# A change to a kernel

A Trainium2 kernel in raw Bass. Each change is traced through the code before it is run; then its result is given, and at the end why.

## The inputs

From the reference program:

~~~python
D_MODEL = 1024
BATCH = 1
SEQ = 512
DEPTH = 2
N_A_LAYERS = DEPTH // 2
N_B_LAYERS = DEPTH - N_A_LAYERS
HEAD_DIM = 64
ROPE_DIMS = HEAD_DIM // 4
ROPE_THETA = 500000.0
NORM_EPS = 1e-5
Q_BLOCK = 128
DIFF_HEADS = 6
DIFF_V_DIM = 2 * HEAD_DIM
DIFF_QK_WIDTH = DIFF_HEADS * 2 * HEAD_DIM
DIFF_V_WIDTH = DIFF_HEADS * DIFF_V_DIM
MEM_TOKENS = 256
MEM_HEADS = 4
MEM_Q_WIDTH = MEM_HEADS * HEAD_DIM
DIL_GROUPS = ((128, 1), (512, 4), (2048, 16))
DIL_HEADS = 12
DIL_BLOCK = 128
DIL_QK_WIDTH = len(DIL_GROUPS) * DIL_HEADS * HEAD_DIM
A_IN_WIDTH = 2 * DIFF_QK_WIDTH + DIFF_V_WIDTH + MEM_Q_WIDTH
B_IN_WIDTH = DIL_QK_WIDTH + MEM_Q_WIDTH
MIX_OUT_WIDTH = DIFF_V_WIDTH + MEM_Q_WIDTH
PEER_HEADS = 8
PEER_N_KEYS = 128
PEER_N_EXPERTS = PEER_N_KEYS ** 2
PEER_TOPK = 16
PEER_QUERY_DIM = 256
PEER_HALF = PEER_QUERY_DIM // 2
PEER_CHUNK = 128
kernel_name = "hybrid_diffattn_dilated_peer_yoco"
_drawn_inputs = setup_inputs
def setup_inputs(seed: int = 0) -> dict:
    key = jax.random.key(seed)
    ks = jax.random.split(key, 18)
    f32 = jnp.float32
    def nrm(k, shape, scale):
        return jax.random.normal(k, shape, f32) * scale
    def gain(k, shape):
        return 1.0 + 0.02 * jax.random.normal(k, shape, f32)
    D = D_MODEL
    return {
        "x": nrm(ks[0], (BATCH, SEQ, D), 1.0),
        "mem": nrm(ks[1], (BATCH, MEM_TOKENS, D), 1.0),
        "norm_mix": gain(ks[2], (DEPTH, D)),
        "a_w_in": nrm(ks[3], (N_A_LAYERS, D, A_IN_WIDTH), D ** -0.5),
        "a_lambda": nrm(ks[4], (N_A_LAYERS, 4, HEAD_DIM), 0.1),
        "a_subln": gain(ks[5], (N_A_LAYERS, DIFF_V_DIM)),
        "b_w_in": nrm(ks[6], (N_B_LAYERS, D, B_IN_WIDTH), D ** -0.5),
        "norm_mem": gain(ks[7], (DEPTH, D)),
        "w_mem_kv": nrm(ks[8], (DEPTH, D, 2 * MEM_Q_WIDTH), D ** -0.5),
        "w_out": nrm(ks[9], (DEPTH, MIX_OUT_WIDTH, D), MIX_OUT_WIDTH ** -0.5),
        "norm_ffn": gain(ks[10], (DEPTH, D)),
        "peer_wq": nrm(ks[11], (DEPTH, D, PEER_HEADS * PEER_QUERY_DIM), D ** -0.5),
        "peer_keys": nrm(ks[12], (DEPTH, PEER_HEADS, 2, PEER_N_KEYS, PEER_HALF), PEER_HALF ** -0.5),
        "peer_u": nrm(ks[13], (DEPTH, PEER_N_EXPERTS, D), D ** -0.5),
        "peer_v": nrm(ks[14], (DEPTH, PEER_N_EXPERTS, D), PEER_TOPK ** -0.5),
        "shared_norm": gain(ks[15], (D,)),
        "shared_w_kv": nrm(ks[16], (D, 2 * DIL_QK_WIDTH), D ** -0.5),
        "final_norm": gain(ks[17], (D,)),
    }
def setup_inputs(seed=0):
    import zlib
    import numpy as np
    out = dict(_drawn_inputs(seed))
    spreads = {}
    factors = {'a_lambda': 3.219,
     'norm_mem': 7.605,
     'shared_norm': 7.251,
     'final_norm': 8.28,
     'a_subln': 2.968,
     'norm_ffn': 2.975}
    for name, (base, spread) in spreads.items():
        noise = np.random.default_rng([zlib.crc32(name.encode()), seed]).standard_normal(out[name].shape)
        drawn = base * np.exp(spread * noise) if base else spread * noise
        out[name] = jnp.asarray(drawn.astype(out[name].dtype))
    for name, factor in factors.items():
        out[name] = (out[name] * factor).astype(out[name].dtype)
    return out
~~~

## The kernel

This version passes the check below. Parts that the changes do not touch are left out, as marked.

~~~python
import math
from contextlib import ExitStack
import numpy as np
import concourse.bass as bass
from concourse import mybir
F32 = mybir.dt.float32
F32R = mybir.dt.float32r
BF16 = mybir.dt.bfloat16
U32 = mybir.dt.uint32
ALU = mybir.AluOpType
ACT = mybir.ActivationFunctionType
AX = mybir.AxisListType
ds = bass.ds
P = 128
D = 1024
S = 512
M = 256
HD = 64
KC = D // P
TT = S // P
MT = M // P
# ... lines 22 to 33 left out
HEADS = 8
# ... lines 35 to 37 left out
HC = 2
CH = 2 * HC
# ... lines 40 to 57 left out
    def sb(self, name, shape, dt=F32):
        return self.ctx.enter_context(self.nc.sbuf_tensor(f"{self.name}_{name}", shape, dt))
# ... lines 60 to 81 left out
def rstd_stage(nc, name, src, width, out):
    n_src = len(src)
    with Stage(nc, name) as st:
        junk = st.sb("junk", [P, width])
        ssq = st.sb("ssq", [P, n_src])
        squared, meaned, rooted, done = [st.sem(s) for s in ("squared", "meaned", "rooted", "done")]
        with nc.Block() as block:
            @block.vector
            def _(dve):
# ... lines 91 to 96 left out
                dve.tensor_scalar(ssq[:, :], ssq[:, :], 1.0 / width, EPS, ALU.mult, ALU.add).then_inc(meaned, 1)
# ... lines 98 to 104 left out
def turn_stage(nc, name, ident, parts, out, gain):
    out_hi, out_lo = out
    n_part = len(parts)
    with Stage(nc, name) as st:
        rowscaled = any(p[1] is not None for p in parts)
        scaled = st.sb("scaled", [P, n_part, KC * P]) if rowscaled else None
        bank = st.ps("bank", [P, 4, 512])
        rows_ready, turned, hi_ready, moved = [st.sem(s) for s in ("rows_ready", "turned", "hi_ready", "moved")]
        def moves(f):
# ... lines 114 to 116 left out
        with nc.Block() as block:
            @block.tensor
            def _(pe):
                for f in range(KC):
# ... lines 121 to 127 left out
                    last.then_inc(turned, 1)
            @block.scalar
            def _(act):
                for f in range(KC):
                    act.wait_ge(turned, f + 1)
                    for hi, _, fr in moves(f):
                        last = act.activation(hi, fr, ACT.Copy, scale=1.0 if gain(f) is None else gain(f))
                    last.then_inc(hi_ready, 1)
            @block.vector
            def _(dve):
# ... lines 138 to 140 left out
                for f in range(KC):
                    dve.wait_ge(hi_ready, f + 1)
                    for hi, lo, fr in moves(f):
                        last = dve.scalar_tensor_tensor(out=lo, in0=fr, scalar=1.0 if gain(f) is None else gain(f),
                                                        in1=hi.bitcast(F32), op0=ALU.mult, op1=ALU.subtract)
                    last.then_inc(moved, 1)
                dve.wait_ge(moved, KC)
def feature_proj_stage(nc, name, w_dram, first, n_tiles, h, cols, out, rope=None):
    turns = n_tiles // 2
    h_hi, h_lo = h
    with Stage(nc, name) as st:
        w = st.sb("w", [P, 2, KC, P])
        w_hi = st.sb("w_hi", [P, 2, KC, P], F32R)
        w_lo = st.sb("w_lo", [P, 2, KC, P], F32R)
        bank = st.ps("bank", [P, 2, 512])
        w_loaded = [st.sem(f"w_loaded{u}") for u in range(2)]
        hi_ready, lo_ready, summed, bank_free = [
            st.sem(s) for s in ("hi_ready", "lo_ready", "summed", "bank_free")]
        if rope:
            cos, sin, swap = rope
# ... lines 161 to 164 left out
        def flat(t, u):
            return t[:, u, :, :].rearrange("p k f -> p (k f)")
        with nc.Block() as block:
            @block.sync
            def _(sp):
                for u in range(2):
                    sp.dma_start(w[:, u, :, :], w_dram[first + u]).then_inc(w_loaded[u], 16)
                if turns > 1:
                    with sp.Fori(1, turns) as i:
                        for u in range(2):
                            sp.wait_ge(lo_ready, i * 2 + (u - 1))
# ... lines 176 to 178 left out
            def _(act):
                with act.Fori(0, turns) as i:
                    for u in range(2):
                        act.wait_ge(w_loaded[u], i * 16 + 16)
                        act.wait_ge(summed, i * 2 + (u + 1))
                        act.activation(flat(w_hi, u), flat(w, u), ACT.Copy).then_inc(hi_ready, 1)
            @block.gpsimd
            def _(pool):
                with pool.Fori(0, turns) as i:
                    for u in range(2):
                        pool.wait_ge(hi_ready, i * 2 + (u + 1))
                        pool.tensor_tensor(flat(w_lo, u), flat(w, u), flat(w_hi, u).bitcast(F32),
                                           ALU.subtract).then_inc(lo_ready, 1)
            @block.tensor
            def _(pe):
                pe.sem_inc(summed, 2)
                def product(i, u):
                    pe.wait_ge(lo_ready, i * 2 + (u + 1))
                    pe.wait_ge(bank_free, i * 2 + (u + 1))
                    for k in range(KC):
                        for s, (a, b) in enumerate(((w_hi, h_hi), (w_lo, h_hi), (w_hi, h_lo))):
# ... lines 200 to 202 left out
                def swap_product(i, u):
                    pe.wait_ge(sin_ready, i * 2 + (u + 1))
                    pe.wait_ge(rot_done, i * 2 + (u + 1))
                    pe.matmul(rbank[:, u, 0:cols], swap[:, :], tsin[:, u, 0:cols],
# ... lines 207 to 223 left out
            def _(dve):
# ... lines 225 to 227 left out
                def halves(i, u):
                    dve.wait_ge(summed, i * 2 + (u + 3))
                    dve.wait_ge(rot_done, i * 2 + (u + 1))
                    dve.tensor_tensor(tsin[:, u, 0:cols], bank[:, u, 0:cols], sin[:, 0:cols],
                                      ALU.mult).then_inc(sin_ready, 1)
                    dve.tensor_tensor(tcos[:, u, 0:cols], bank[:, u, 0:cols], cos[:, 0:cols],
# ... lines 234 to 256 left out
def token_proj_stage(nc, name, w_dram, first, n_chunks, cw, lhs, out, add=False):
# ... lines 258 to 260 left out
    with Stage(nc, name) as st:
        w = st.sb("w", [P, 2, KC, cw])
        w_hi = st.sb("w_hi", [P, 2, KC, cw], F32R)
        w_lo = st.sb("w_lo", [P, 2, KC, cw], F32R)
        bank = st.ps("bank", [P, 4, 512])
        w_loaded = [st.sem(f"w_loaded{u}") for u in range(2)]
        hi_ready, lo_ready, summed, moved = [st.sem(s) for s in ("hi_ready", "lo_ready", "summed", "moved")]
        def piece(t, c, s):
            return t[:, c % 2, s * KS:(s + 1) * KS, :].rearrange("p k f -> p (k f)")
        with nc.Block() as block:
            @block.sync
            def _(sp):
                for c in range(n_chunks):
                    if c >= 2:
                        sp.wait_ge(lo_ready, (c - 1) * NS)
                    sp.dma_start(w[:, c % 2, :, :], w_dram[first + c]).then_inc(w_loaded[c % 2], 16)
            @block.scalar
            def _(act):
                for c in range(n_chunks):
# ... lines 280 to 282 left out
                    for s in range(NS):
                        act.activation(piece(w_hi, c, s), piece(w, c, s), ACT.Copy).then_inc(hi_ready, 1)
            @block.gpsimd
            def _(pool):
                for c in range(n_chunks):
                    for s in range(NS):
                        pool.wait_ge(hi_ready, c * NS + s + 1)
                        pool.tensor_tensor(piece(w_lo, c, s), piece(w, c, s), piece(w_hi, c, s).bitcast(F32),
                                           ALU.subtract).then_inc(lo_ready, 1)
            @block.tensor
            def _(pe):
                for c in range(n_chunks):
                    for t in range(tiles):
                        n = c * tiles + t
                        if n >= 4:
                            pe.wait_ge(moved, n - 3)
                        for k in range(KC):
                            if t == 0 and k % KS == 0:
                                pe.wait_ge(lo_ready, c * NS + k // KS + 1)
                            for s, (a, b) in enumerate(((0, w_hi), (0, w_lo), (1, w_hi))):
                                mm = pe.matmul(bank[:, n % 4, 0:cw], lhs[t](c, k, a), b[:, c % 2, k, :],
                                               start=(k == 0 and s == 0), stop=(k == KC - 1 and s == 2))
                        mm.then_inc(summed, 1)
            @block.vector
            def _(dve):
                for c in range(n_chunks):
                    for t in range(tiles):
                        n = c * tiles + t
                        dve.wait_ge(summed, n + 1)
                        to = out(t, c)
                        if add:
                            dve.tensor_tensor(to, bank[:, n % 4, 0:cw], to, ALU.add).then_inc(moved, 1)
                        else:
                            dve.tensor_copy(to, bank[:, n % 4, 0:cw]).then_inc(moved, 1)
def attention_stage(nc, name, ident, units, width, vw, neg_lam=None):
    diff = neg_lam is not None
    n_units = len(units)
    with Stage(nc, name) as st:
        e = st.sb("e", [P, 2, 2, 512])
        eT = st.sb("eT", [P, 2, 768 if not diff else 512])
        comb = st.sb("comb", [P, 2, 512]) if diff else None
        stat = st.sb("stat", [P, 2, 8])
        s_ps = st.ps("s_ps", [P, 2, 2, 512])
        t_ps = st.ps("t_ps", [P, 2, 512])
        o_ps = st.ps("o_ps", [P, 2, 512])
        scored, maxed, biased, exped, mixed, turned, t_moved, valued, o_moved, own = [
            st.sem(s) for s in ("scored", "maxed", "biased", "exped", "mixed", "turned", "t_moved",
# ... lines 330 to 335 stand in the diff
                def scores(n):
                    if n >= 2:
                        pe.wait_ge(exped, n - 1)
                    for col, q, k, mask in units[n][0]:
                        b, c0, w = col // 512, col % 512, k.shape[-1]
                        to = s_ps[:, n % 2, b, c0:c0 + w]
                        mm = pe.matmul(to, q, k, start=True, stop=mask is None, skip_group_check=True)
                        if mask is not None:
                            m, off, idb = mask
                            mm = pe.matmul(s_ps[:, n % 2, b, c0 + off:c0 + off + m.shape[-1]], idb, m,
                                           start=False, stop=True, skip_group_check=True)
                    mm.then_inc(scored, 1)
# ... lines 348 to 354 stand in the diff
                            e[:, n % 2, b // 4, (b % 4) * P:(b % 4 + 1) * P]
# ... lines 356 to 362 stand in the diff
                    for b, v in enumerate(blocks):
                        mm = pe.matmul(o_ps[:, n % 2, 0:vw], eT[:, n % 2, b * P:(b + 1) * P], v,
                                       start=(b == 0), stop=(b == len(blocks) - 1))
                    mm.then_inc(valued, 1)
                scores(0)
                for n in range(n_units):
                    if n + 1 < n_units:
                        scores(n + 1)
                    if n:
                        outputs(n - 1)
                    values(n)
                outputs(n_units - 1)
            @block.scalar
            def _(act):
                def move_turned(n):
# ... lines 378 to 386 stand in the diff
                        act.wait_ge(mixed if diff else turned, n - 1)
                    w = n_cols(n)
                    if diff:
                        for p in range(2):
                            ins = act.activation(e[:, n % 2, p, 0:w], s_ps[:, n % 2, p, 0:w], ACT.Exp,
                                                 bias=stat[:, n % 2, 2 + p:3 + p], scale=SCALE,
                                                 accum_out=stat[:, n % 2, 4 + p:5 + p])
                    else:
                        ins = act.activation(
                            e[:, n % 2, :, :].rearrange("p a b -> p (a b)")[:, 0:w],
                            s_ps[:, n % 2, :, :].rearrange("p a b -> p (a b)")[:, 0:w], ACT.Exp,
                            bias=stat[:, n % 2, 2:3], scale=SCALE, accum_out=stat[:, n % 2, 4:5])
                    ins.then_inc(exped, 1)
                    if n:
                        move_turned(n - 1)
                move_turned(n_units - 1)
# ... lines 403 to 408 stand in the diff
                                      ALU.mult).then_inc(o_moved, 1)
                for n in range(n_units):
                    w = n_cols(n)
                    dve.wait_ge(scored, n + 1)
                    if diff:
                        dve.tensor_reduce(stat[:, n % 2, 0:2], s_ps[:, n % 2, :, 0:w], AX.X, ALU.max).then_inc(maxed, 1)
                    else:
                        dve.tensor_reduce(stat[:, n % 2, 0:1],
                                          s_ps[:, n % 2, :, :].rearrange("p a b -> p (a b)")[:, 0:w],
                                          AX.X, ALU.max).then_inc(maxed, 1)
                    dve.wait_ge(maxed, n + 1)
                    k = 2 if diff else 1
                    if n >= 2:
# ... lines 422 to 427 stand in the diff
                    dve.wait_ge(exped, n + 1)
                    step(dve.reciprocal(stat[:, n % 2, 6:6 + k], stat[:, n % 2, 4:4 + k]))
                    if diff:
                        step(dve.scalar_tensor_tensor(out=stat[:, n % 2, 7:8], in0=stat[:, n % 2, 4:5],
                                                      scalar=neg_lam, in1=stat[:, n % 2, 7:8],
                                                      op0=ALU.mult, op1=ALU.mult))
                        if n >= 2:
                            dve.wait_ge(turned, n - 1)
# ... lines 436 to 441 stand in the diff
    with Stage(nc, "lam") as st:
        junk = st.sb("junk", [P, HD])
        dots = st.sb("dots", [P, 2])
        dotted, exped, own = st.sem("dotted"), st.sem("exped"), st.sem("own")
        with nc.Block() as block:
            @block.vector
            def _(dve):
                for n in range(2):
                    dve.tensor_tensor_reduce(junk[:, :], lam_rows[:, 2 * n * HD:(2 * n + 1) * HD],
                                             lam_rows[:, (2 * n + 1) * HD:(2 * n + 2) * HD], 1.0, 0.0,
                                             ALU.mult, ALU.add, dots[:, n:n + 1]).then_inc(dotted, 1)
                    dve.wait_ge(dotted, n + 1)
                dve.wait_ge(exped, 1)
                step = Steps(dve, own)
                step(dve.tensor_tensor(neg_lam, dots[:, 1:2], dots[:, 0:1], ALU.subtract))
                step(dve.tensor_scalar(neg_lam, neg_lam, -LAMBDA_INIT, None, ALU.add))
            @block.scalar
            def _(act):
                act.wait_ge(dotted, 2)
                act.activation(dots[:, :], dots[:, :], ACT.Exp).then_inc(exped, 1)
def subln_stage(nc, o, gain, gain_out):
    with Stage(nc, "subln") as st:
        sq = st.sb("sq", [P, TT, DIFF_HEADS * P])
        ss = st.sb("ss", [P, TT * DIFF_HEADS])
        own, meaned, rooted = st.sem("own"), st.sem("meaned"), st.sem("rooted")
        with nc.Block() as block:
            @block.vector
            def _(dve):
                step = Steps(dve, own)
                view = o[:, :, 0:DIFF_HEADS * P]
                step(dve.tensor_tensor(sq[:, :, :], view, view, ALU.mult))
                for t in range(TT):
                    step.mark(dve.tensor_reduce(ss[:, t * DIFF_HEADS:(t + 1) * DIFF_HEADS],
                                                sq[:, t, :].rearrange("p (h c) -> p h c", c=P), AX.X, ALU.add))
                step(dve.tensor_scalar(gain_out, gain, 1.0 - LAMBDA_INIT, None, ALU.mult))
                dve.tensor_scalar(ss[:, :], ss[:, :], 1.0 / P, EPS, ALU.mult, ALU.add).then_inc(meaned, 1)
                dve.wait_ge(rooted, 1)
                step(dve.reciprocal(ss[:, :], ss[:, :]))
                for t in range(TT):
                    for h in range(DIFF_HEADS):
                        n = t * DIFF_HEADS + h
                        step.mark(dve.tensor_scalar(o[:, t, h * P:(h + 1) * P], o[:, t, h * P:(h + 1) * P],
                                                    ss[:, n:n + 1], None, ALU.mult))
                step.wait()
            @block.scalar
            def _(act):
                act.wait_ge(meaned, 1)
                act.activation(ss[:, :], ss[:, :], ACT.Sqrt).then_inc(rooted, 1)
class Hidden:
    def __init__(self, st, x_hi, x_lo, u_dram, h_dram, first):
        self.x_hi, self.x_lo, self.u_dram, self.h_dram, self.first = x_hi, x_lo, u_dram, h_dram, first
        self.raw = st.sb("u_raw", [P, 2, HC, KC, P])
        self.hi = st.sb("u_hi", [P, 2, HC, KC, P], F32R)
        self.lo = st.sb("u_lo", [P, 2, HC, KC, P], F32R)
        self.h_sb = st.sb("h_sb", [P, 2, HC, S])
        self.h_ps = st.ps("h_ps", [P, HC, 512])
        self.loaded = [st.sem(f"u_loaded{u}") for u in range(2)]
# ... lines 499 to 510 stand in the diff
        sp.wait_ge(self.gelued, m * (2 * HC) + HC * (u + 2))
        sp.dma_start(self.h_dram[ds(m + self.first // 2, 1), :, HC * u:HC * (u + 1), :]
                     .rearrange("o i b t -> (o i) b t"), self.h_sb[:, u, :, :]).then_inc(self.stored[u], 16)
    def stored_all(self, sp, chunks):
        for u in range(2):
            sp.wait_ge(self.stored[u], 16 * (chunks // 2 + 1))
    def prime_scalar(self, act):
        act.sem_inc(self.gelued, HC)
        for u in range(2):
            act.sem_inc(self.stored[u], 16)
# ... lines 521 to 527 stand in the diff
        for b in blocks:
# ... lines 529 to 537 stand in the diff
        steps = [(b, k, s) for b in range(HC) for k in range(KC) for s in range(3)]
# ... lines 539 to 547 stand in the diff
            mm = pe.matmul(self.h_ps[:, b, :], w[:, u, b, k, :], mv[:, k, :], start=(k == 0 and s == 0), stop=last)
            if last:
                mm.then_inc(self.hidden, 1)
def route_stage(nc, name, ident, iota16, keysT, qT, routeT, experts):
    HP = 2 * HEADS
    PER = NK // HC // 2 // TT
    HM = PER // 2
    HK = HEADS * TOPK
    with Stage(nc, name) as st:
        q_tile = st.sb("q_tile", [P, HP, P])
        sc = st.sb("sc", [P, HP, NK])
        rest = st.sb("rest", [P, HP, NK])
        best = st.sb("best", [P, HP, TOPK])
        best_at = st.sb("best_at", [P, HP, TOPK], U32)
        best_f = st.sb("best_f", [P, HP, TOPK])
        cand = sc[:, :, :].rearrange("p (h a) n -> p h (a n)", a=2)
        crest = rest[:, :, :].rearrange("p (h a) n -> p h (a n)", a=2)
        top = st.sb("top", [P, HEADS, TOPK])
        top_at = st.sb("top_at", [P, HEADS, TOPK], U32)
        pos = st.sb("pos", [P, 2, HK], U32)
        pos_f = st.sb("pos_f", [P, 2, HK])
        hit = rest[:, :, :].rearrange("p a (b c) -> p (a b) c", c=TOPK)
        pick = st.sb("pick", [P, 2, HK])
        shifted = st.sb("shifted", [P, HEADS, TOPK])
        gate = st.sb("gate", [P, HEADS, TOPK])
        gsum = st.sb("gsum", [P, HEADS])
        idle = st.sb("idle", [P, 1])
        s_ps = st.ps("s_ps", [P, 4, 512])
        t_ps = st.ps("t_ps", [P, 512])
        q_loaded, scored, moved, own, shift_done, exped, routed, turned, done = [
            st.sem(s) for s in ("q_loaded", "scored", "moved", "own", "shift_done", "exped", "routed",
                                "turned", "done")]
        hid = Hidden(st, *experts, 0)
        with nc.Block() as block:
            @block.sync
            def _(sp):
                def load_q(t):
                    sp.dma_start(q_tile[:, :, :], qT[:, :, ds(t * P, P)]).then_inc(q_loaded, 16)
# ... lines 586 to 593 left out
                sp.dma_start(q_tile[:, :, :], qT[:, :, 0:P]).then_inc(q_loaded, 16)
                for u in range(2):
                    sp.dma_start(hid.raw[:, u, :, :, :], hid.u_dram[u]).then_inc(hid.loaded[u], 16)
# ... lines 597 to 606 left out
            def _(pe):
                hid.prime_tensor(pe)
                with pe.Fori(0, TT) as t:
# ... lines 610 to 620 left out
                    pe.transpose(t_ps[:, 0:P], pick[:, 0, :], ident[:, :])
                    pe.transpose(t_ps[:, P:2 * P], pick[:, 1, :], ident[:, :])
                    pe.transpose(t_ps[:, 2 * P:3 * P], gate[:, :, :].rearrange("p h k -> p (h k)"),
                                 ident[:, :]).then_inc(turned, 1)
            @block.scalar
            def _(act):
                hid.prime_scalar(act)
                act.sem_inc(moved, 1)
                def turn(t, last):
                    act.wait_ge(scored, t + 1)
                    act.wait_ge(done, t + 1)
                    for b in range(4):
                        ins = act.activation(sc[:, 4 * b:4 * b + 4, :].rearrange("p h n -> p (h n)"),
                                             s_ps[:, b, :], ACT.Copy)
# ... lines 635 to 647 left out
            def _(dve):
# ... lines 649 to 653 left out
                def top16(n, val, at, src, left):
# ... lines 655 to 657 left out
                    for r in range(n):
                        step.mark(dve.max_index(at[:, r, 0:8], val[:, r, 0:8], src[:, r, :]))
# ... lines 660 to 664 left out
                    for r in range(n):
                        step.mark(dve.max_index(at[:, r, 8:16], val[:, r, 8:16], left[:, r, :]))
                    settled()
                with dve.Fori(0, TT) as t:
# ... lines 669 to 681 left out
                    dve.tensor_tensor(shifted[:, :, :], top[:, :, :],
                                      top[:, :, 0:1].broadcast_to([P, HEADS, TOPK]),
                                      ALU.subtract).then_inc(shift_done, 1)
                    flat = top_at[:, :, :].rearrange("p h k -> p (h k)")
                    step.mark(dve.tensor_scalar(pos[:, 0, :], flat, 4, None, ALU.logical_shift_right))
                    step(dve.tensor_scalar(pos[:, 1, :], flat, TOPK - 1, None, ALU.bitwise_and))
# ... lines 688 to 705 left out
                    dve.wait_ge(turned, t + 1)
                    dve.tensor_scalar(routeT[:, :, ds(t * P, P)],
                                      t_ps[:, 0:3 * P].rearrange("p (a b) -> p a b", b=P), 1.0, None,
                                      ALU.mult).then_inc(done, 1)
def gate_stage(nc, name, iota_row, routeT, g_dram, experts):
    BATCH = 8
    SLOTS = 2 * BATCH
    PARTS = TB // 4 // 2
    with Stage(nc, name) as st:
# ... lines 715 to 721 left out
        bank = st.ps("bank", [P, 4, 512])
# ... lines 723 to 725 left out
        hid = Hidden(st, *experts, NK // HC // 2)
        with nc.Block() as block:
            @block.vector
            def _(dve):
                step = Steps(dve, own)
                step(dve.tensor_copy(gate_hi[:, :], routeT[:, 2, :]))
                step(dve.tensor_tensor(gate_lo[:, :], routeT[:, 2, :], gate_hi[:, :].bitcast(F32), ALU.subtract))
                wide = [P, BATCH, NK]
                iota = iota_row[:, :].unsqueeze(1).broadcast_to(wide)
                with dve.Fori(0, S // SLOTS) as i:
                    for u in range(2):
                        t = i * SLOTS + u * BATCH
                        at = slice(u * BATCH, (u + 1) * BATCH)
# ... lines 739 to 743 left out
                        dve.tensor_tensor(rows[:, at, :], iota, per_token(routeT[:, 0, ds(t, BATCH)]), ALU.is_equal)
                        dve.wait_ge(equal, i * 2 + (u + 1))
                        dve.tensor_tensor(cols_hi[:, at, :], cols_eq[:, u, :, :],
                                          per_token(gate_hi[:, ds(t, BATCH)].bitcast(F32)), ALU.mult)
                        dve.tensor_tensor(cols_lo[:, at, :], cols_eq[:, u, :, :],
# ... lines 749 to 771 left out
            def _(act):
# ... lines 773 to 776 left out
                def move(pair, b, q):
                    act.wait_ge(multiplied, pair * (2 * TB) + (b * TB + 4 * q + 4 + SLOTS))
                    act.activation(gbuf[b][:, :, 4 * q:4 * q + 4].rearrange("p j t -> p t j"),
                                   bank[:, q % 4, :].rearrange("p (t j) -> p t j", j=NK), ACT.Copy).then_inc(moved, 1)
                def block_of_tokens(pair, b, last):
                    act.wait_ge(stored[b], pair * 16 + 16)
                    for u in range(2):
                        if u == 0 or not last:
                            hid.split_hi(act, pair * 2 + (b + u), (u + 1) % 2)
                        for q in range(PARTS):
                            move(pair, b, u * PARTS + q)
                            if q % (PARTS // HC) == PARTS // HC - 1:
                                b_done = q // (PARTS // HC)
# ... lines 790 to 797 left out
            def _(sp):
# ... lines 799 to 806 left out
                for u in range(2):
                    sp.dma_start(hid.raw[:, u, :, :, :], hid.u_dram[hid.first + u]).then_inc(hid.loaded[u], 16)
# ... lines 809 to 816 left out
def expert_stage(nc, name, v_dram, h_dram, g_dram, x):
    HALF = D // 2
    with Stage(nc, name) as st:
        v_raw = st.sb("v_raw", [P, 2, CH, D])
        v_hi = st.sb("v_hi", [P, 2, CH, D], F32R)
        v_lo = st.sb("v_lo", [P, 2, CH, D], F32R)
        w_raw = st.sb("w_raw", [P, 2, CH, S])
        g_sb = st.sb("g_sb", [P, 2, NTB, CH, TB])
        w_hi = st.sb("w_hi", [P, 2, CH, S], F32R)
        w_lo = st.sb("w_lo", [P, 2, CH, S], F32R)
        bank = st.ps("bank", [P, TT, 2, 512])
        v_loaded, h_loaded, g_loaded = [[st.sem(f"{s}_loaded{c}") for c in range(2)] for s in "vhg"]
        v_hi_ready, v_lo_ready, weighted, w_hi_ready, w_lo_ready, valued, added = [
            st.sem(s) for s in ("v_hi_ready", "v_lo_ready", "weighted", "w_hi_ready", "w_lo_ready",
                                "valued", "added")]
        def flat(t, u):
            return t[:, u, :, :].rearrange("p b d -> p (b d)")
        with nc.Block() as block:
            @block.sync
            def _(sp):
                def load(m, u, wait):
                    if wait:
                        sp.wait_ge(w_lo_ready, m * 2 + (u - 1))
                    sp.dma_start(w_raw[:, u, :, :], h_dram[ds(m * 2 + u, 1)]
                                 .rearrange("o i b t -> (o i) b t")).then_inc(h_loaded[u], 16)
                    sp.dma_start(g_sb[:, u, :, :, :], g_dram[:, 0:NTB, ds((m * 2 + u) * CH, CH), :])\
                        .then_inc(g_loaded[u], 16)
                    if wait:
                        sp.wait_ge(v_lo_ready, m * (2 * CH) + (u - 1) * CH)
                    sp.dma_start(v_raw[:, u, :, :], v_dram[ds(m * 2 + u, 1)]
                                 .rearrange("o i b d -> (o i) b d")).then_inc(v_loaded[u], 16)
                for u in range(2):
                    load(0, u, False)
                with sp.Fori(1, NCH // 2) as m:
                    for u in range(2):
                        load(m, u, True)
            @block.scalar
            def _(act):
# ... lines 855 to 865 stand in the diff
                    for u in range(2):
                        for b in range(CH):
                            pool.wait_ge(v_hi_ready, m * (2 * CH) + (u * CH + b + 1))
                            pool.tensor_tensor(v_lo[:, u, b, :], v_raw[:, u, b, :], v_hi[:, u, b, :].bitcast(F32),
                                               ALU.subtract).then_inc(v_lo_ready, 1)
            @block.vector
            def _(dve):
                with dve.Fori(0, NCH // 2) as m:
                    for u in range(2):
                        dve.wait_ge(h_loaded[u], m * 16 + 16)
                        dve.wait_ge(g_loaded[u], m * 16 + 16)
                        h = w_raw[:, u, :, :].rearrange("p b (n t) -> p b n t", t=TB)
                        dve.tensor_tensor(h, h, g_sb[:, u, :, :, :].rearrange("p n b t -> p b n t"),
                                          ALU.mult).then_inc(weighted, 1)
                        dve.wait_ge(w_hi_ready, m * 2 + (u + 1))
                        dve.tensor_tensor(flat(w_lo, u), flat(w_raw, u), flat(w_hi, u).bitcast(F32),
                                          ALU.subtract).then_inc(w_lo_ready, 1)
                dve.wait_ge(valued, NCH + 2)
                for t in range(TT):
                    to = x[:, t, :]
                    dve.tensor_tensor(to, bank[:, t, :, :].rearrange("p a b -> p (a b)"), to,
                                      ALU.add).then_inc(added, 1)
                dve.wait_ge(added, TT)
            @block.tensor
            def _(pe):
                pe.sem_inc(valued, 2)
                def chunk(m, u, first=False, last=False):
                    pe.wait_ge(w_lo_ready, m * 2 + (u + 1))
                    for b in range(CH):
                        pe.wait_ge(v_lo_ready, m * (2 * CH) + (u * CH + b + 1))
                        for t in range(TT):
                            for s, (w, v) in enumerate(((w_hi, v_hi), (w_hi, v_lo), (w_lo, v_hi))):
                                for half in range(2):
                                    mm = pe.matmul(bank[:, t, half, :], w[:, u, b, t * P:(t + 1) * P],
                                                   v[:, u, b, half * HALF:(half + 1) * HALF],
                                                   start=first and b == 0 and s == 0,
                                                   stop=last and b == CH - 1 and s == 2)
                    mm.then_inc(valued, 1)
# ... lines 904 to 927 left out
def trunk(nc, a, out):
    with ExitStack() as ctx:
        def sb(name, shape, dt=F32):
            return ctx.enter_context(nc.sbuf_tensor(name, shape, dt))
# ... lines 932 to 935 left out
        swap = sb("swap", [P, P])
        cos = sb("cos", [P, S])
        sin = sb("sin", [P, S])
# ... lines 939 to 953 left out
        with Stage(nc, "start") as st:
            wide = st.sb("wide", [P, P])
            lam_rows = st.sb("lam_rows", [P, 4 * HD])
            narrow("first", wide, [
                (x[:, :, :], a["x"][0].rearrange("(t p) d -> p t d", p=P)),
                (ident[:, :], a["c_ident"]), (iota_row[:, :], a["c_iota"]),
                (swap[:, :], a["c_swap"]), (cos[:, :], a["c_cos"]), (sin[:, :], a["c_sin"]),
# ... lines 961 to 973 left out
        def memory_attention(layer, o, q_memT):
            with Stage(nc, f"mem{layer}") as st:
# ... lines 976 to 978 left out
                kT = st.sb("kT", [P, MT, M])
# ... lines 980 to 985 left out
                feature_proj_stage(nc, f"m{layer}k", a[f"w_mem_k{layer}"], 0, 2, mem, M, kT)
                token_proj_stage(nc, f"m{layer}v", a[f"w_mem_v{layer}"], 0, 1, M, token_tiles(mem, MT),
                                 lambda t, c: v[:, t, :])
                units = []
                for h in range(MEM_HEADS):
                    r0 = (h % 2) * HD
                    for t in range(TT):
                        units.append((
                            [(0, q_memT[r0:r0 + HD, h // 2, t * P:(t + 1) * P], kT[r0:r0 + HD, h // 2, :], None)],
                            [v[:, b, h * HD:(h + 1) * HD] for b in range(MT)],
                            o[:, t, D - M + h * HD:D - M + (h + 1) * HD]))
                attention_stage(nc, f"m{layer}a", ident, units, M, HD)
        def mix_out(layer, o, gain, strided):
            with Stage(nc, f"out{layer}") as st:
                oT = pair(st, "oT")
                def columns(t):
                    def at(f):
                        if not strided:
                            return None
                        if f < DIL_HEADS * HD // P:
                            return [p[:, f, t::DIL] for p in oT]
                        return [p[:, f, t * P:(t + 1) * P] for p in oT]
                    return at
                turn_stage(nc, f"o{layer}t", ident, [(o[:, t, :], None, columns(t)) for t in range(TT)], oT, gain)
                token_proj_stage(nc, f"o{layer}w", a[f"w_out{layer}"], 0, 2, 512, token_tiles(oT, TT),
                                 lambda t, c: x[:, t, c * 512:(c + 1) * 512], add=True)
        def peer(layer):
            with Stage(nc, f"peer{layer}") as st:
                routeT = st.sb("routeT", [P, 3, S])
                h = pair(st, "x")
                experts = (h[0], h[1], a[f"u{layer}"], h_dram)
                x_to_h(f"f{layer}", G_FFN0 + layer, h)
                with Stage(nc, f"rt{layer}") as st2:
                    qT = st2.sb("qT", [P, 2 * HEADS, S])
                    keysT = st2.sb("keysT", [P, 2 * HEADS, NK])
                    load_stage(nc, f"p{layer}l", [(keysT[:, :, :], a[f"keys{layer}"])])
                    feature_proj_stage(nc, f"p{layer}q", a[f"w_peer_q{layer}"], 0, 2 * HEADS, h, S, qT)
                    route_stage(nc, f"p{layer}r", ident, iota_row[:, 0:TOPK], keysT, qT, routeT, experts)
                gate_stage(nc, f"p{layer}g", iota_row, routeT, g_dram, experts)
            expert_stage(nc, f"p{layer}e", a[f"v{layer}"], h_dram, g_dram, x)
        with Stage(nc, "layer0") as st:
            o = st.sb("o", [P, TT, D])
# ... lines 1028 to 1041 stand in the diff
                units = []
                for h in range(NA):
                    for t in range(TT):
                        n = (t + 1) * P
                        units.append((
                            [(512 * p, qT[p * HD:(p + 1) * HD, h, t * P:(t + 1) * P],
                              kT[p * HD:(p + 1) * HD, h, 0:n], (causal[:, :], t * P, ident_b[:, :]))
                             for p in range(2)],
                            [v[:, b, h * P:(h + 1) * P] for b in range(t + 1)],
                            o[:, t, h * P:(h + 1) * P], n))
                attention_stage(nc, "aa", ident, units, None, P, neg_lam[:, :])
                subln_stage(nc, o, subln[:, 0:1], subln[:, 1:2])
            memory_attention(0, o, q_memT)
            mix_out(0, o, lambda f: subln[:, 1:2] if f < NA else None, False)
        peer(0)
        with Stage(nc, "layer1") as st:
            q_memT = st.sb("q_memT", [P, MT, S])
            NT = 3 * DIL_HEADS * HD // P
            with Stage(nc, "dil") as st2:
                kT = st2.sb("kT", [P, NT, S])
                v = st2.sb("v", [P, TT, NT * P])
                def value_tiles(h):
                    return [lambda c, k, part, t=t: h[part][:, k, t * P:(t + 1) * P] if c < 2
                            else h[part][:, k, t::DIL] for t in range(TT)]
                with Stage(nc, "kv_in") as st3:
                    h = pair(st3, "h")
                    x_to_h("sh", G_SHARED, h)
                    feature_proj_stage(nc, "sk", a["w_shared_k"], 0, NT, h, S, kT, (cos, sin, swap))
                    token_proj_stage(nc, "sv", a["w_shared_v"], 0, 6, 384, value_tiles(h),
                                     lambda t, c: v[:, t, c * 384:(c + 1) * 384])
                qT = st2.sb("qT", [P, NT, S])
                with Stage(nc, "q_in") as st3:
                    h = pair(st3, "h2")
                    x_to_h("b1", G_MIX1, h, again=True)
                    feature_proj_stage(nc, "bq", a["w_b_feat"], 0, NT, h, S, qT, (cos, sin, swap))
                    feature_proj_stage(nc, "bm", a["w_b_feat"], NT, MT, h, S, q_memT)
                o_dil = st2.sb("o_dil", [P, TT, DIL_HEADS * HD])
                masks = st2.sb("masks", [P, DIL, S + 2 * P], BF16)
# ... lines 1080 to 1082 left out
                units = []
                for h in range(DIL_HEADS):
                    for r in range(DIL):
                        segs, blocks = [], []
                        for g in range(3):
                            f, r0 = (g * DIL_HEADS + h) // 2, (h % 2) * HD
                            q = qT[r0:r0 + HD, f, r::DIL]
                            hv = (g * DIL_HEADS + h) * HD
                            if g == 0:
                                segs.append((0, q, kT[r0:r0 + HD, f, :], (masks[:, r, 0:S], 0, ident_b[:, :])))
                                blocks += [v[:, b, hv:hv + HD] for b in range(TT)]
                            else:
                                col = S + (g - 1) * P
                                segs.append((col, q, kT[r0:r0 + HD, f, r::DIL],
                                             (masks[:, r, col:col + P], 0, ident_b[:, :])))
                                blocks.append(v[:, r, hv:hv + HD])
                        units.append((segs, blocks, o_dil[:, r, h * HD:(h + 1) * HD]))
                attention_stage(nc, "ba", ident, units, S + 2 * P, HD)
# ... lines 1101 to 1110 left out
def shape_constants():
# ... lines 1112 to 1115 left out
    cos = np.ones((P, S), f4)
    sin = np.zeros((P, S), f4)
    swap = np.zeros((P, P), f4)
    for h in range(P // HD):
        for d in range(half):
            lo, hi = h * HD + d, h * HD + half + d
            cos[lo] = cos[hi] = np.cos(ang[:, d])
            sin[lo] = sin[hi] = np.sin(ang[:, d])
            swap[lo, hi] = 1.0
            swap[hi, lo] = -1.0
# ... lines 1126 to 1133 left out
    return {
        "c_ident": np.eye(P, dtype=f4),
        "c_iota": np.tile(np.arange(P, dtype=f4)[None, :], (P, 1)), "c_swap": swap, "c_cos": cos, "c_sin": sin,
        "c_causal": causal.astype(f4), "c_masks": masks,
    }
def layouts(inp):
# ... lines 1140 to 1148 left out
    r = {
# ... lines 1150 to 1155 left out
        "w_a_feat": feat(np.concatenate([a_w[:, 0:2 * dq], a_w[:, 3 * dq:]], axis=1)),
# ... lines 1157 to 1159 left out
    for l in range(2):
# ... lines 1161 to 1165 left out
        r[f"u{l}"] = inp["peer_u"][l].reshape(NK, NK // HC, HC, KC, P).transpose(1, 4, 2, 3, 0)
# ... lines 1167 to 1179 left out
~~~

## The check

Each version is built for the chip and then run in the instruction-level simulator with its race detector on. The run must end, and the outputs must be finite and agree with the reference within bounds. A version can fail by a data race, a semaphore race, a deadlock, NaN or inf, wrong values, a read of memory that it has not written, or a refusal by the build. The simulator fills memory that was never written with NaN and refuses most reads of bytes that still belong to an earlier tile.

## Change 1, to the kernel above

~~~diff
--- before.py
+++ after.py
@@ -330,6 +330,13 @@
                                 "valued", "o_moved", "own")]
         def n_cols(n):
             return units[n][3] if diff else width
+        def movers(n):
+            w = len(units[n][1]) * P
+            cut = w if diff else 4 * P if w > 4 * P else P
+            return cut, w
+        def turned_cols(lo, hi):
+            return t_ps[:, :, :].rearrange("p a b -> p (a b)")[:, lo:hi]
+        moves = 1 if diff else 2
         with nc.Block() as block:
             @block.tensor
             def _(pe):
@@ -348,7 +355,7 @@
                 def values(n):
                     pe.wait_ge(mixed if diff else exped, n + 1)
                     if n >= 1:
-                        pe.wait_ge(t_moved, n)
+                        pe.wait_ge(t_moved, moves * n)
                     blocks = units[n][1]
                     for b in range(len(blocks)):
                         fr = comb[:, n % 2, b * P:(b + 1) * P] if diff else \
@@ -356,7 +363,7 @@
                         mm = pe.transpose(t_ps[:, b // 4, (b % 4) * P:(b % 4 + 1) * P], fr, ident[:, :])
                     mm.then_inc(turned, 1)
                 def outputs(n):
-                    pe.wait_ge(t_moved, n + 1)
+                    pe.wait_ge(t_moved, moves * (n + 1))
                     if n >= 2:
                         pe.wait_ge(o_moved, n - 1)
                     blocks = units[n][1]
@@ -378,9 +385,8 @@
                     act.wait_ge(turned, n + 1)
                     if n >= 2:
                         act.wait_ge(valued, n - 1)
-                    w = len(units[n][1]) * P
-                    act.activation(eT[:, n % 2, 0:w], t_ps[:, :, :].rearrange("p a b -> p (a b)")[:, 0:w],
-                                   ACT.Copy).then_inc(t_moved, 1)
+                    cut = movers(n)[0]
+                    act.activation(eT[:, n % 2, 0:cut], turned_cols(0, cut), ACT.Copy).then_inc(t_moved, 1)
                 for n in range(n_units):
                     act.wait_ge(biased, n + 1)
                     if n >= 2:
@@ -403,6 +409,12 @@
             @block.vector
             def _(dve):
                 step = Steps(dve, own)
+                def move_turned(n):
+                    dve.wait_ge(turned, n + 1)
+                    if n >= 2:
+                        dve.wait_ge(valued, n - 1)
+                    cut, w = movers(n)
+                    dve.tensor_copy(eT[:, n % 2, cut:w], turned_cols(cut, w)).then_inc(t_moved, 1)
                 def finish(n):
                     dve.wait_ge(valued, n + 1)
                     dve.tensor_scalar(units[n][2], o_ps[:, n % 2, 0:vw], stat[:, n % 2, 6:7], None,
@@ -422,6 +434,8 @@
                         dve.wait_ge(exped, n - 1)
                     dve.tensor_scalar(stat[:, n % 2, 2:2 + k], stat[:, n % 2, 0:k], -SCALE, None,
                                       ALU.mult).then_inc(biased, 1)
+                    if n and not diff:
+                        move_turned(n - 1)
                     if n >= 2:
                         finish(n - 2)
                         dve.wait_ge(o_moved, n - 1)
@@ -436,6 +450,8 @@
                         dve.scalar_tensor_tensor(out=comb[:, n % 2, 0:w], in0=e[:, n % 2, 1, 0:w],
                                                  scalar=stat[:, n % 2, 7:8], in1=e[:, n % 2, 0, 0:w],
                                                  op0=ALU.mult, op1=ALU.add).then_inc(mixed, 1)
+                if not diff:
+                    move_turned(n_units - 1)
                 for n in range(max(0, n_units - 2), n_units):
                     finish(n)
 def lambda_stage(nc, lam_rows, neg_lam):
@@ -499,12 +515,11 @@
         self.stored = [st.sem(f"h_stored{u}") for u in range(2)]
         self.hi_ready, self.lo_ready, self.hidden, self.gelued = [
             st.sem(s) for s in ("hi_ready", "lo_ready", "hidden", "gelued")]
-    def flat(self, t, u):
-        return t[:, u, :, :, :].rearrange("p b k i -> p (b k i)")
+    def flat(self, t, u, b):
+        return t[:, u, b, :, :].rearrange("p k i -> p (k i)")
     def load(self, sp, m, u, wait=True):
         if wait:
-            sp.wait_ge(self.hi_ready, m * 2 + (u - 1))
-            sp.wait_ge(self.lo_ready, m * 2 + (u - 1))
+            sp.wait_ge(self.lo_ready, m * (2 * HC) + HC * (u - 1))
         sp.dma_start(self.raw[:, u, :, :, :], self.u_dram[ds(m * 2 + (self.first + u), 1)]
                      .rearrange("o p b k i -> (o p) b k i")).then_inc(self.loaded[u], 16)
     def store(self, sp, m, u):
@@ -521,7 +536,8 @@
     def split_hi(self, act, m, u):
         act.wait_ge(self.loaded[u], m * 16 + 16)
         act.wait_ge(self.hidden, m * (2 * HC) + HC * (u + 1))
-        act.activation(self.flat(self.hi, u), self.flat(self.raw, u), ACT.Copy).then_inc(self.hi_ready, 1)
+        for b in range(HC):
+            act.activation(self.flat(self.hi, u, b), self.flat(self.raw, u, b), ACT.Copy).then_inc(self.hi_ready, 1)
     def gelu(self, act, m, u, blocks=range(HC)):
         if blocks[0] == 0:
             act.wait_ge(self.stored[u], m * 16 + 16)
@@ -529,9 +545,10 @@
             act.wait_ge(self.hidden, m * (2 * HC) + (HC * (u + 2) + b + 1))
             act.activation(self.h_sb[:, u, b, :], self.h_ps[:, b, :], ACT.Gelu).then_inc(self.gelued, 1)
     def split_lo(self, pool, m, u):
-        pool.wait_ge(self.hi_ready, m * 2 + (u + 1))
-        pool.tensor_tensor(self.flat(self.lo, u), self.flat(self.raw, u), self.flat(self.hi, u).bitcast(F32),
-                           ALU.subtract).then_inc(self.lo_ready, 1)
+        for b in range(HC):
+            pool.wait_ge(self.hi_ready, m * (2 * HC) + (HC * u + b + 1))
+            pool.tensor_tensor(self.flat(self.lo, u, b), self.flat(self.raw, u, b),
+                               self.flat(self.hi, u, b).bitcast(F32), ALU.subtract).then_inc(self.lo_ready, 1)
     def prime_tensor(self, pe):
         pe.sem_inc(self.hidden, 2 * HC)
     def product(self, pe, m, u, part, parts):
@@ -539,9 +556,8 @@
         n = len(steps) // parts
         for at in range(part * n, (part + 1) * n):
             b, k, s = steps[at]
-            if at == 0:
-                pe.wait_ge(self.lo_ready, m * 2 + (u + 1))
             if k == 0 and s == 0:
+                pe.wait_ge(self.lo_ready, m * (2 * HC) + (HC * u + b + 1))
                 pe.wait_ge(self.gelued, m * (2 * HC) + (HC * u + b + 1))
             w, mv = ((self.hi, self.x_hi), (self.lo, self.x_hi), (self.hi, self.x_lo))[s]
             last = k == KC - 1 and s == 2
@@ -855,11 +871,11 @@
                 with act.Fori(0, NCH // 2) as m:
                     for u in range(2):
                         act.wait_ge(valued, m * 2 + (u + 1))
+                        act.wait_ge(weighted, m * 2 + (u + 1))
+                        act.activation(flat(w_hi, u), flat(w_raw, u), ACT.Copy).then_inc(w_hi_ready, 1)
                         act.wait_ge(v_loaded[u], m * 16 + 16)
                         for b in range(CH):
                             act.activation(v_hi[:, u, b, :], v_raw[:, u, b, :], ACT.Copy).then_inc(v_hi_ready, 1)
-                        act.wait_ge(weighted, m * 2 + (u + 1))
-                        act.activation(flat(w_hi, u), flat(w_raw, u), ACT.Copy).then_inc(w_hi_ready, 1)
             @block.gpsimd
             def _(pool):
                 with pool.Fori(0, NCH // 2) as m:
@@ -1028,14 +1044,13 @@
             q_memT = st.sb("q_memT", [P, MT, S])
             NA = DIFF_HEADS
             with Stage(nc, "diff") as st2:
-                qT = st2.sb("qT", [P, NA, S])
-                kT = st2.sb("kT", [P, NA, S])
+                qkT = st2.sb("qkT", [P, 2 * NA, S])
+                qT, kT = qkT[:, 0:NA, :], qkT[:, NA:, :]
                 v = st2.sb("v", [P, TT, NA * P])
                 with Stage(nc, "a_in") as st3:
                     h = pair(st3, "h")
                     x_to_h("a0", G_MIX0, h)
-                    feature_proj_stage(nc, "aq", a["w_a_feat"], 0, NA, h, S, qT, (cos, sin, swap))
-                    feature_proj_stage(nc, "ak", a["w_a_feat"], NA, NA, h, S, kT, (cos, sin, swap))
+                    feature_proj_stage(nc, "aqk", a["w_a_feat"], 0, 2 * NA, h, S, qkT, (cos, sin, swap))
                     feature_proj_stage(nc, "am", a["w_a_feat"], 2 * NA, MT, h, S, q_memT)
                     token_proj_stage(nc, "av", a["w_a_tok"], 0, 2, 384, token_tiles(h, TT),
                                      lambda t, c: v[:, t, c * 384:(c + 1) * 384])
~~~

### Trace

1. Hunks in diff order.
 - Attention helpers: `movers(n)`, `turned_cols`, `moves` (1 for diff, 2 otherwise), over `t_ps` columns.
 - `values` and `outputs`: `t_moved` thresholds become `moves * n` and `moves * (n + 1)`.
 - Scalar `move_turned`: copies only columns 0 to `cut` of `t_ps` into `eT`.
 - Vector `move_turned`: new copy of columns `cut` to `w`, called after `biased` and once after the loop.
 - `Hidden`: `hi_ready` and `lo_ready` count per block (HC = 2); `flat` gains `b`; `load` loses its `hi_ready` wait.
 - `product`: the `lo_ready` wait moves to the start of each block.
 - Expert stage: the scalar queue does `w_hi` before `v_hi`.
 - Layer 0: `qT` and `kT` become views of `qkT`; two projections become one of 12 tiles.

2. Shapes of the split. Diff units give `cut = w`, and the vector mover is guarded by `not diff`, so there is no empty copy. Dilated units have 4 + 1 + 1 = 6 blocks, w = 768, cut = 512: scalar takes columns 0 to 511, vector 512 to 767. `t_ps` is `[P, 2, 512]` in F32, one 2 KiB bank per 512 columns, so the engines read different banks. Memory units have MT = 2 blocks, w = 256, cut = 128: scalar reads 0 to 127, vector 128 to 255, both inside bank 0. This is followed in step 6.

3. Can `t_moved` be met by the wrong increments? Unit 0 gives one increment from each engine. `outputs(0)` waits for 2, then `values(1)` waits for 2. Neither mover can start unit 1 before `turned` is 2, which `values(1)` raises after its wait. So at threshold 2 only the two unit-0 increments exist. For unit 5 the threshold before `values(5)` is 10, and `turned` has reached only 5, capping the sum at 10. Every wait needs all the increments possible by then. No semaphore ambiguity remains.

4. Does the vector queue deadlock? At n = 0 it raises `biased` to 1 and waits for `exped` 1. PE does `scores(0)`, `scores(1)`, `values(0)` after `exped` 1.
 - At n = 1 vector raises `biased` to 2 before waiting for `turned` 1, so scalar can do exp 1 and its own move of unit 0.
 - At n = 2 `scores(2)` needs only `exped` 1. Vector raises `biased` to 3, waits for `turned` 2 (`values(1)`: `exped` 2, `t_moved` 2), copies, then `finish(0)` waits for `valued` 1.
 - At the end, vector does the move of N-1 before `finish(N-2)`. `values(N-1)` needs `outputs(N-2)`, which needs `o_moved` N-3, supplied by `finish(N-4)`. `outputs(N-1)` needs `o_moved` N-2, supplied by `finish(N-3)` in the last trip.
 Every wait has an earlier producer, so the cycle does not exist.

5. Is `eT` safe? The slot n % 2 was read by `outputs(n-2)`, which raises `valued` to n-1. Both movers have `if n >= 2` and wait for `valued` n-1. The two writes cover disjoint columns, and `outputs(n)` waits for both. `values(n)` overwrites `t_ps` only after `t_moved` 2n, so both readers of the previous contents have ended. The vector operand is a single F32 PSUM input with an SBUF output, which is legal.

6. What orders the two reads of bank 0 for the memory units? Scalar: `act.wait_ge(turned, n + 1)`, then `act.activation(eT[:, n % 2, 0:cut], turned_cols(0, cut), ...)`. Vector: `dve.wait_ge(turned, n + 1)`, then `dve.tensor_copy(eT[:, n % 2, cut:w], turned_cols(cut, w))`.
 - For unit 0, scalar reaches its move after exp 1, vector after `biased` 2, and each then needs the same `turned` 1. Scalar never waits on the vector copy of that unit and vector waits for exp 1 only after its copy: `dve.wait_ge(exped, n + 1)` follows. Neither direction is ordered.
 - For the final unit both simply wait for `turned` N, and vector's copy and scalar's activation are released by the same increment. Vector has already consumed `exped` N, so scalar's last exp is over: the two reads start together.
 - The Trainium skill's PSUM page states that ScalarE and VectorE reads of one bank and quadrant at the same time collide, reads against reads and disjoint columns included, with wrong data returned. All 128 partitions take part, so every quadrant is shared.
 The old code had one engine move `t_ps`, so this conflict is introduced here. Whether the simulator's detector reports a pair of reads is not shown, which leaves doubt about detection only.

7. `Hidden` counts. Load of m = 1, u = 0 waits for `lo_ready` 4 - 2 = 2, both blocks of chunk 0; u = 1 waits for 4. A finished low part implies its high part was done, since pool waits for `hi_ready` block by block, so the dropped wait is covered. `product` at m = 0, u = 1, b = 1 waits for 0 + 2 + 1 + 1 = 4, the fourth block. `split_hi` still waits for `hidden` of the chunk two earlier before overwriting either block, and pool follows it, so the `lo` buffer inherits that order. The callers of these methods are partly left out, but the printed thresholds all scale by HC consistently.

8. Expert order. Chunk 2 on scalar waits for `valued` 3, that is PE chunk 0, then `weighted` 3. That needs the h and g loads, gated by `w_lo_ready` 1, met from chunk 0. SP then waits for `v_lo_ready` 4, also from chunk 0, whose `v_hi` instructions precede chunk 2 on the scalar queue. `w_hi`, `v_hi` and `w_lo` are overwritten only behind `valued`. No cycle and no lost order is found.

9. Merged projection. `qkT` has 12 tiles and the same bytes as the two old tensors. With 12 tiles `turns` is 6 and weights 0 to 11 are read; the memory projection still starts at 12. `kT = qkT[:, NA:, :]` gives tiles 6 to 11, the former `ak` order. The attention slices index within six tiles. The output lines are left out, yet the dilated call uses 18 tiles with the same function, so the count brings no new shape limit.

10. Weighing. Counting, deadlock, buffer reuse and the merged tensor all close. The remaining fault is step 6: in both memory attentions two engines read halves of one PSUM bank with no order between them, and the last unit releases them together. The dilated split at 512 avoids exactly this, while `else P` does not. The expected first failure is a PSUM bank conflict at layer 0's memory attention, with moderate doubt because both accesses are reads.

Verdict before the run: it fails with a data race (chance of passing: 44 in 100).

### Result

The version failed with a data race.

~~~text
PsumBankConflict: PSUM bank conflict (core 0): Activation READ(m0a_t_ps) and the earlier DVE READ(m0a_t_ps) both use PSUM bank 4, partitions 0-31, and nothing orders them: the earlier instruction is DVE instruction #278 and engine Activation is only synchronized with DVE instructions through #277.
Prior Instruction I-2663 : DVE TensorCopy wait:S[m0a_turned]>=1 out=[dt.float32@m0a_eT_set+128:[[1536, 128], [1, 128]]] in=[dt.float32@m0a_t_ps_set+128:[[1024, 128], [1, 128]]]  update:S[m0a_t_moved]++1
Current Instruction I-2562 : ACT Activation wait:S[m0a_turned]>=1 out=[dt.float32@m0a_eT_set:[[1536, 128], [1, 128]]] in=[dt.float32@m0a_t_ps_set:[[1024, 128], [1, 128]], 0, 1, 0] func=ActivationFunctionType.Copy  update:S[m0a_t_moved]++1
~~~

## Trying a fix

Step 6 found this fault: DVE #278, TensorCopy I-2663, reads `m0a_t_ps` from column 128 while Activation I-2562 reads from column 0, both in PSUM bank 4. A repair must separate the halves by bank; placing block 1 in the second `t_ps` bank keeps both movers unordered.

~~~diff
--- before.py
+++ after.py
@@ -361,5 +361,7 @@
                         fr = comb[:, n % 2, b * P:(b + 1) * P] if diff else \
                             e[:, n % 2, b // 4, (b % 4) * P:(b % 4 + 1) * P]
-                        mm = pe.transpose(t_ps[:, b // 4, (b % 4) * P:(b % 4 + 1) * P], fr, ident[:, :])
+                        cut = movers(n)[0]
+                        at = b * P + (4 * P - cut if b * P >= cut else 0)
+                        mm = pe.transpose(turned_cols(at, at + P), fr, ident[:, :])
                     mm.then_inc(turned, 1)
                 def outputs(n):
@@ -415,5 +417,5 @@
                         dve.wait_ge(valued, n - 1)
                     cut, w = movers(n)
-                    dve.tensor_copy(eT[:, n % 2, cut:w], turned_cols(cut, w)).then_inc(t_moved, 1)
+                    dve.tensor_copy(eT[:, n % 2, cut:w], turned_cols(4 * P, 4 * P + w - cut)).then_inc(t_moved, 1)
                 def finish(n):
                     dve.wait_ge(valued, n + 1)
~~~

Memory block 1 now lands at column 512, so scalar reads the first bank and vector the second. Dilated and diff blocks keep their columns, `eT` keeps its layout, and no count or allocation changes. `values` waits for both movers before rewriting either bank. The remaining risk is a later fault hidden by this one, in the `Hidden` counts behind left-out callers or in the expert order; the printed thresholds agree, so passing is likely. Chance of passing: 90 in 100.

The patched version passed the check.

The run confirms that with the memory halves in two `t_ps` banks the whole version passes, the dilated split, the `Hidden` counts, the expert order and the merged projection included, though no run tested one of these alone; the patched version was not run on a chip. The patch cures the fault, adds no wait and gives up no part of the change. The try's "must" is too strong: a wait that orders the two reads would also remove the fault, and so would one engine moving the whole memory unit. The last needs more than a new `cut` in `movers`: `moves` must be 1 for those units and the vector copy, empty by then, must be left out.

## Why change 1 failed

The case turns on a rule from the message and from the Trainium skill's PSUM page: ScalarE and VectorE accesses to one bank and quadrant must be ordered, reads included, even at disjoint columns. Before the change only the scalar queue moved `t_ps`, so its reads had no second reader to meet.

A run of the failing version on a chip would go wrong if the reads overlap: that page measures `PSUM_COLLISION` and wrong data. This kernel was not run on one.

The trace in hindsight. Step 6 decided it, and it holds: both halves lay in the first bank of `t_ps`, with no wait between the movers. Its unit-0 case is the pair that the message reports; its final-unit case was not reached. Its open doubt, whether the detector reports two reads, is settled: it does. The message's bank 4 is consistent, since `s_ps` takes four banks first. The counts in steps 3, 4, 7 and 8 come out the same when recomputed. Step 7 left the callers unseen, and step 9 rested on left-out output lines; the patched version keeps both changes and passed.

To carry over. When a PSUM evacuation is split between ScalarE and VectorE, check for every caller's width that the two pieces share no 2 KiB bank within a 32-partition quadrant, or that a wait orders the two reads; disjoint columns of one bank are not enough.
